# A change to a kernel

A Trainium2 kernel in raw Bass. Each change is traced through the code before it is run; then its result is given, and at the end why.

## The inputs

From the reference program:

~~~python
D_MODEL = 1024
BATCH = 1
SEQ = 512
DEPTH = 1
GM_WIDTH = D_MODEL // 2
GM_GROUPS = 8
GM_CHUNK = 128
DIL_PAIRS = ((128, 1), (512, 4), (2048, 16))
N_DIL = len(DIL_PAIRS)
HEADS_PER_GROUP = 8
HEAD_DIM = 64
ATT_WIDTH = HEADS_PER_GROUP * HEAD_DIM
N_ATT_HEADS = N_DIL * HEADS_PER_GROUP
ATT_BLOCK = 128
NEG_INF = -1e30
REL_BUCKETS = 32
REL_MAX_EXACT = 16
REL_MAX_DIST = 2048
N_EXPERTS = 32
TOP_K = 4
D_EXPERT = D_MODEL
SWIGLU_LIMIT = 7.0
SWIGLU_ALPHA = 1.702
MOE_BLOCK = 128
DN_ALPHA = (2 * DEPTH) ** 0.25
DN_BETA = (8 * DEPTH) ** -0.25
LN_EPS = 1e-5
UV_COLS = 2 * GM_WIDTH
QKV_COLS = N_DIL * 3 * ATT_WIDTH
GATE_COLS = 2 * D_MODEL
IN_COLS = UV_COLS + QKV_COLS + GATE_COLS
_first_inputs = first_inputs
_narrow_inputs = first_inputs
GRID_W = 64
CTX_LEN = 256
M_HEADS = 4
M_DH = 128
M_W = M_HEADS * M_DH
M_CHUNK = 128
CONV_W = 3
N_GATES = 4 * M_HEADS
A_HEADS = 8
A_KV = 2
A_REP = A_HEADS // A_KV
A_DH = 64
A_W = A_HEADS * A_DH
A_KVW = A_KV * A_DH
Q_BLOCK = 128
def setup_inputs(seed=0):
    out = dict(first_inputs(seed))
    for name, value in second_inputs(seed + 1).items():
        if name != "x":
            out[name + "_2"] = value
    return out
def setup_inputs(seed=0):
    import zlib
    import numpy as np
    out = dict(_drawn_inputs(seed))
    spreads = {}
    factors = {'conv_b_2': 64.0, 'mh_norm_w_2': 3.776}
    for name, (base, spread) in spreads.items():
        noise = np.random.default_rng([zlib.crc32(name.encode()), seed]).standard_normal(out[name].shape)
        drawn = base * np.exp(spread * noise) if base else spread * noise
        out[name] = __import__('jax').numpy.asarray(drawn.astype(out[name].dtype))
    for name, factor in factors.items():
        out[name] = (out[name] * factor).astype(out[name].dtype)
    return out
~~~

## The kernel

This version passes the check below. Parts that the changes do not touch are left out, as marked.

~~~python
from contextlib import ExitStack
import numpy as np
import concourse.bass as bass
from concourse import mybir
ALU = mybir.AluOpType
ACT = mybir.ActivationFunctionType
F32 = mybir.dt.float32
I32 = mybir.dt.int32
U32 = mybir.dt.uint32
AX_X = mybir.AxisListType.X
P = 128
T = 512
NT = T // P
D = 1024
KD = D // P
W = 512
# ... lines 17 to 23 left out
AH, DH = 8, 64
# ... lines 25 to 30 left out
NBLK = T * TOPK // BLK + NE - 1
LIMIT, SWIGLU = 7.0, 1.702
TC = 256
NTC = TC // P
# ... lines 35 to 46 left out
def build(nc, A, K, out, dram):
    with ExitStack() as ctx:
        def sb(name, shape, dt=F32, c=ctx):
            return c.enter_context(nc.sbuf_tensor(name, shape, dt))
        ident = sb("ident", [P, P])
# ... lines 52 to 54 left out
        ps = ctx.enter_context(nc.psum_tensor("ps", [P, 8, W], F32))
# ... lines 56 to 58 left out
        with ExitStack() as early:
            wt = sb("wt", [P, NUNIT, 2, D], c=early)
            s_w = [nc.alloc_semaphore(f"e_w{u}") for u in range(NUNIT)]
            with ExitStack() as first:
# ... lines 63 to 65 left out
                gB = flat[:, 0:KD * T].rearrange("p (f t) -> p f t", f=KD)
                mT = flat[:, 6 * D:6 * D + KD * T].rearrange("p (f t) -> p f t", f=KD)
                yT = sb("yT", [P, 2, NT, T], c=first)
                hT = sb("hT", [P, KD, T], c=first)
                s_wb = [nc.alloc_semaphore(f"g_wb{u}") for u in range(2)]
                first_mix(nc, A, K, dram, ident, tri, mod, x, ps, yT, hT, qkv, ring, mT, gB, s_wb)
                end_stage(nc)
                first_merge(nc, A, K, dram, ident, tri, mod, x, ps, yT, hT, ring, mT, gB, blocks, pos, w4, wt, s_w, s_wb)
                end_stage(nc)
            s_modc, s_cx = (nc.alloc_semaphore(f"p_{n}") for n in ("modc", "cx"))
            experts(nc, A, K, dram, ident, mod, ps, blocks, wt, s_w, s_modc, s_cx)
# ... lines 77 to 79 left out
        with ExitStack() as second:
            flat = uv[:, :, :, :].rearrange("p n a d -> p (n a d)")
            TA, NA = T + TC, NT + NTC
            ends = [0]
            for n in (8 * TA, NA * MH * (MD + 1), (NA + NT) * MH * MD, NA * 784):
                ends.append(ends[-1] + n)
            parts = [flat[:, a:b] for a, b in zip(ends, ends[1:])]
            S = dict(ct=parts[0], va=parts[1].rearrange("p (t h c) -> p t h c", t=NA, h=MH), ko=parts[2],
                     zr=parts[3].rearrange("p (t c) -> p t c", t=NA), bg=sb("bg", [P, 16], c=second), flat=flat)
# ... lines 89 to 91 left out
            second_project(nc, A, K, dram, ident, mod, x, ps, S, mix, pos, w4, s_modc, s_cx)
            end_stage(nc)
            s_wout = [nc.alloc_semaphore(f"q_wout{u}") for u in range(2)]
            second_heads(nc, A, K, dram, ident, tri, mod, ps, S, mix, s_wout)
            end_stage(nc)
        route_peer(nc, A, K, dram, ident, tri, mod, x, ps, mix, out, uv, s_wout)
def first_mix(nc, A, K, dram, ident, tri, mod, x, ps, yT, hT, qkv, ring, mT, gB, s_wb):
# ... lines 99 to 118 left out
    with ExitStack() as ctx:
        def sb(name, shape, dt=F32):
            return ctx.enter_context(nc.sbuf_tensor(name, shape, dt))
        def sem(name):
            return take(nc, "f_" + name)
        with ExitStack() as ctx2:
# ... lines 125 to 223 left out
            def natural_rows(g, t):
                if g == 0:
                    return [(slice(0, P), dram["o"][g, t * P:(t + 1) * P, :])]
                rows = dram["o"][g].rearrange("(i r) c -> r i c", r=DIL[g])
                if g == 1:
                    return [(slice(0, P), rows[t])]
                return [(slice(32 * a, 32 * a + 32), rows[4 * t + a]) for a in range(4)]
# ... lines 231 to 235 left out
            with nc.Block() as block:
                @block.sync
                def _(sp):
# ... lines 239 to 251 left out
                    for v, name in enumerate(("c", "c_2", "c_ctx_2")):
                        sp.dma_start(cc[:, v, :], A[name].rearrange("(k p) -> p k", p=P), allow_slow_non_contiguous=True).then_inc(s_c, 16)
                    sp.dma_start(x[:, :, :], A["x"].rearrange("(t p) d -> p t d", p=P)).then_inc(s_x, 16)
                    for u in range(4):
                        k0 = 0
                        for part in head[u]:
                            kn = part.shape[1]
                            sp.dma_start(part, A["w_ada_units"][u].rearrange("p (k w) -> p k w", k=KD)[:, k0:k0 + kn, :]
                                         ).then_inc(s_head[u], 16)
                            k0 += kn
# ... lines 262 to 281 left out
                    for n, name in enumerate(names):
# ... lines 283 to 316 left out
                def _(pool):
                    pool.dma_start(mod[:, 0:MT], A["b_ada"].unsqueeze(0)[:, 0:MT].broadcast_to([P, MT])).then_inc(s_b1, 16)
                    pool.dma_start(ident[:, :], K["ident"]).then_inc(s_const, 16)
# ... lines 320 to 347 left out
                    for kind, (g, at) in enumerate(((0, 255), (0, 127), (1, 255))):
# ... lines 349 to 361 left out
                def _(pe):
# ... lines 363 to 371 left out
                    for g in range(GG):
                        last = nc.tensor.transpose(ps[:, 6 + g // 4, (g % 4) * P:(g % 4 + 1) * P], wsr[:, g, :], ident[:, :])
# ... lines 374 to 384 left out
                    for t in range(NT):
                        pe.wait_ge(s_h, t + 1)
                        for b in range(2):
                            if 2 * t + b >= 2:
                                pe.wait_ge(s_hT, 2 * t + b - 1)
                            for k in range(4):
                                last = nc.tensor.transpose(ps[:, b, k * P:(k + 1) * P],
                                                           h[:, t % 2, (4 * b + k) * P:(4 * b + k + 1) * P], ident[:, :])
# ... lines 393 to 421 left out
                    def gating(t):
# ... lines 423 to 433 left out
                        for c in range(4):
                            last = nc.tensor.transpose(ps[:, 5, c * P:(c + 1) * P], ya[:, t % 2, c * P:(c + 1) * P], ident[:, :])
                        last.then_inc(s_yat, 1)
                    def attention(n):
# ... lines 438 to 457 left out
                        for b in range(1 + back):
                            for hh in range(AH):
                                last = nc.tensor.transpose(ps[:, 4 + 2 * b + hh // 4, (hh % 4) * P:(hh % 4 + 1) * P],
                                                           L[:, hh, b * P:(b + 1) * P], ident[:, :])
# ... lines 462 to 493 left out
                    for t in range(NT):
# ... lines 495 to 499 left out
                        for c in range(4):
                            last = nc.tensor.transpose(ps[:, 4 + t % 2, c * P:(c + 1) * P], yb[:, t % 2, c * P:(c + 1) * P], ident[:, :])
                        last.then_inc(s_ybt, 1)
                @block.scalar
                def _(act):
# ... lines 505 to 510 left out
                    for m in range(2 * NT):
                        act.wait_ge(s_ht, m + 1)
                        t, b = m // 2, m % 2
                        nc.scalar.copy(hT[:, 4 * b:4 * b + 4, t * P:(t + 1) * P],
                                       ps[:, b, :].rearrange("p (k q) -> p k q", k=4)).then_inc(s_hT, 1)
                    def evacuate(m):
# ... lines 517 to 541 left out
                        elif name[0] == "V":
                            act.copy(qkv[:, g % 2, 2, j, :], src).then_inc(s_free, 1)
# ... lines 544 to 546 left out
                        else:
                            dst = qkv[:, g % 2, 0 if name[0] == "q" else 1, j, :]
                            act.copy(dst.rearrange("p (r i) -> p r i", r=DIL[g]), permuted(src, g)).then_inc(s_free, 1)
# ... lines 550 to 564 left out
                    for t in range(NT):
                        act.wait_ge(s_yat, t + 1)
                        act.copy(yT[:, 0, :, t * P:(t + 1) * P], ps[:, 5, :].rearrange("p (c q) -> p c q", c=4)).then_inc(s_yaT, 1)
# ... lines 568 to 574 left out
                    for t in range(NT):
# ... lines 576 to 580 left out
                        act.copy(yT[:, 1, :, t * P:(t + 1) * P], ps[:, 4 + t % 2, :].rearrange("p (c q) -> p c q", c=4)).then_inc(s_ybT, 1)
                @block.vector
                def _(dve):
# ... lines 584 to 598 left out
                    def accumulate(u):
                        outs = late[u][2]
                        for q in range(4):
                            dve.wait_ge(s_quarter[q], 16 * (u + 1))
                            for kk in range(2):
                                k = 2 * q + kk
                                for o, (v, _) in enumerate(outs):
# ... lines 606 to 682 left out
                    for n in range(12):
# ... lines 684 to 701 left out
                        for i, src in enumerate((mx, den[:, n % 2, :])):
# ... lines 703 to 749 left out
def first_merge(nc, A, K, dram, ident, tri, mod, x, ps, yT, hT, ring, mT, gB, blocks, pos, w4, wt, s_w, s_wb):
    PAD = 16
    with ExitStack() as ctx:
        def sb(name, shape, dt=F32):
            return ctx.enter_context(nc.sbuf_tensor("g_" + name, shape, dt))
        def sem(name):
            return take(nc, "g_" + name)
# ... lines 757 to 763 left out
        thr = sb("thr", [P, T // BLK])
# ... lines 765 to 771 left out
        full = sb("full", [P, NE, T // BLK])
# ... lines 773 to 786 left out
        with nc.Block() as block:
# ... lines 788 to 815 left out
            def _(pe):
# ... lines 817 to 832 left out
                def logits(t):
                    pe.wait_ge(s_h2, t + 1)
                    for b in range(2):
                        for k in range(4):
                            last = nc.tensor.transpose(ps[:, 2 * t + b, k * P:(k + 1) * P],
                                                       h2[:, t, (4 * b + k) * P:(4 * b + k + 1) * P], ident[:, :])
# ... lines 839 to 868 left out
            def _(act):
# ... lines 870 to 873 left out
                def keep(t):
                    for b in range(2):
                        act.wait_ge(s_turn, 2 * t + b + 1)
                        act.copy(h2T[:, 4 * b:4 * b + 4, t * P:(t + 1) * P],
# ... lines 878 to 890 left out
            def _(dve):
# ... lines 892 to 934 left out
                link(dve.tensor_scalar(thr[:, :], iot[:, 0:T // BLK], float(BLK), None, ALU.mult))
# ... lines 936 to 947 left out
                link(dve.tensor_tensor(full[:, :, :], cnt[:, 0, :].unsqueeze(2).broadcast_to([P, NE, T // BLK]),
                                       thr[:, :].unsqueeze(1).broadcast_to([P, NE, T // BLK]), ALU.is_gt))
# ... lines 950 to 973 left out
def experts(nc, A, K, dram, ident, mod, ps, blocks, wt, s_w, s_modc, s_cx):
    with ExitStack() as ctx:
        def sb(name, shape, dt=F32):
            return ctx.enter_context(nc.sbuf_tensor("e_" + name, shape, dt))
        def sem(name):
            return take(nc, "e_" + name)
# ... lines 980 to 995 left out
        s_at, s_aT, s_y, s_out, s_dve, s_go = (sem(n) for n in ("at", "aTs", "y", "out", "dve", "go"))
# ... lines 997 to 999 left out
        with nc.Block() as block:
# ... lines 1001 to 1047 left out
            def _(pe):
                def turn(dst, src, done):
                    for k in range(4):
                        last = nc.tensor.transpose(ps[:, dst, k * P:(k + 1) * P], src[:, k * P:(k + 1) * P], ident[:, :])
# ... lines 1052 to 1072 left out
                def down(i, e):
                    pe.wait_ge(s_y, i + 1)
                    pe.wait_ge(s_aT, i + 1)
# ... lines 1076 to 1087 left out
                with pe.Fori(0, (NBLK - 1) // 2) as pair:
                    for b in (1, 0):
                        i = pair * 2 + (2 - b)
                        with pe.If(i < nb):
# ... lines 1092 to 1095 left out
                            turn(AT, ut, s_at)
# ... lines 1097 to 1102 left out
                turn(AT, ut, s_at)
                down(nb - 1, last)
            @block.scalar
            def _(act):
                def keep(dst, at, turned, i, kept):
                    act.wait_ge(turned, i + 1)
                    nc.scalar.copy(dst, ps[:, at, :].rearrange("p (k q) -> p k q", k=4)).then_inc(kept, 1)
# ... lines 1110 to 1126 left out
                with act.Fori(0, (NBLK - 1) // 2) as pair:
                    for b in (1, 0):
                        i = pair * 2 + (2 - b)
                        with act.If(i < nb):
                            keep(aT[:, :, :], AT, s_at, i - 1, s_aT)
# ... lines 1132 to 1137 left out
                keep(aT[:, :, :], AT, s_at, nb - 1, s_aT)
# ... lines 1139 to 1192 left out
def second_project(nc, A, K, dram, ident, mod, x, ps, S, mix, pos, w4, s_modc, s_cx):
    NSLOT, NBANK = 3, 6
    TA = T + TC
# ... lines 1196 to 1207 left out
    last_of = [max(m for m, o in enumerate(outputs) if o[0] == n) for n in range(len(units))]
    seen = [sum(units[i][1] == units[n][1] for i in range(n + 1)) for n in range(len(units))]
    O_FIRST = len(outputs) - NT
    with ExitStack() as ctx:
        def sb(name, shape, dt=F32):
            return ctx.enter_context(nc.sbuf_tensor("p_" + name, shape, dt))
        def sem(name):
            return take(nc, "p_" + name)
        ring = sb("ring", [P, NSLOT, KD, W])
        hT = sb("hT", [P, KD, T])
# ... lines 1218 to 1241 left out
        with nc.Block() as block:
            @block.sync
            def _(sp):
                rows = dram["modr"].rearrange("r w -> (r w)").unsqueeze(0)
                def weights(n):
                    (c0, width), slot = units[n]
                    sp.dma_start(ring[:, slot, :, 0:width], A["w_in_2"].rearrange("(k p) n -> p k n", p=P)[:, :, c0:c0 + width]
# ... lines 1249 to 1255 left out
                for n in range(2, len(units)):
# ... lines 1257 to 1259 left out
                    else:
                        before = max(i for i in range(n) if units[i][1] == units[n][1])
                        sp.wait_ge(s_full, (last_of[before] if before not in (3, 4) else max(
                            m for m, o in enumerate(outputs) if o[0] == before)) + 1)
# ... lines 1264 to 1286 left out
            def _(pe):
                def turn(i):
                    pe.wait_ge(s_h, i + 1)
                    for b in range(2):
# ... lines 1291 to 1293 left out
                        for k in range(4):
                            last = nc.tensor.transpose(ps[:, NBANK + b, k * P:(k + 1) * P],
                                                       h[:, i % 2, (4 * b + k) * P:(4 * b + k + 1) * P], ident[:, :])
# ... lines 1297 to 1331 left out
                for t in range(NT + NTC):
                    if t >= 2:
                        pe.wait_ge(s_kc, t - 1)
                    for hh in range(MH):
                        last = nc.tensor.transpose(ps[:, NBANK + t % 2, hh * P:(hh + 1) * P], ct[:, 4 + hh, t * P:(t + 1) * P], ident[:, :])
# ... lines 1337 to 1340 left out
            def _(act):
# ... lines 1342 to 1349 left out
                def keep(i):
                    dst, t = (hTc, i) if i < NTC else (hT, i - NTC)
                    for b in range(2):
                        act.wait_ge(s_ht, 2 * i + b + 1)
                        act.copy(dst[:, 4 * b:4 * b + 4, t * P:(t + 1) * P],
# ... lines 1355 to 1358 left out
                def evacuate(m):
# ... lines 1360 to 1363 left out
                    if kind == "r":
                        at = 512 if units[n][0] == R1 else 0
                        act.copy(S["zr"][:, j, at:at + width], src[:, 0:width]).then_inc(s_free, 1)
                    elif kind == "v":
                        act.copy(S["va"][:, j, :, 0:MD], src.rearrange("p (h c) -> p h c", h=MH)).then_inc(s_free, 1)
                    elif kind == "o":
                        act.activation(S["om"][:, j, :], src, ACT.Sigmoid).then_inc(s_free, 1)
                    else:
                        c = 4 * (n - 3) + j
                        if a:
                            act.copy(ct[:, c, T:], src[:, 0:TC]).then_inc(s_free, 1)
# ... lines 1375 to 1379 left out
                        act.copy(zp[:, c % 2, 1:T + 1], src[:, 0:T]).then_inc(s_free, 1)
                        act.wait_ge(s_free, c + 7)
                        act.copy(zp[:, c % 2, T + 3:T + 3 + TC], ct[:, c, T:]).then_inc(s_zp, 1)
# ... lines 1383 to 1410 left out
                for t in range(NT + NTC):
                    act.wait_ge(s_kt, t + 1)
                    act.copy(S["kt"][:, t], ps[:, NBANK + t % 2, :].rearrange("p (h c) -> p h c", h=MH)).then_inc(s_kc, 1)
# ... lines 1414 to 1416 left out
            def _(dve):
# ... lines 1418 to 1452 left out
                for c in range(8):
                    dve.wait_ge(s_zp, c + 1)
                    for a in range(2):
                        o, z0, n = (ct[:, c, T:], T + 2, TC) if a else (ct[:, c, 0:T], 0, T)
# ... lines 1457 to 1464 left out
def second_heads(nc, A, K, dram, ident, tri, mod, ps, S, mix, s_wout):
    AHEADS, AKV, REP = 8, 2, 4
    TA = T + TC
    NA = NT + NTC
    NSTEP = NA
    steps = [(NT + s, NT + NTC - 1 - s) for s in range(NTC)] + [(s, NT - 1 - s) for s in range(NT)]
    with ExitStack() as ctx:
        def sb(name, shape, dt=F32):
            return ctx.enter_context(nc.sbuf_tensor("h_" + name, shape, dt))
        def sem(name):
            return take(nc, "h_" + name)
        ct = S["ct"].rearrange("p (f t) -> p f t", f=8)
        zr, va, kt, om = S["zr"], S["va"], S["kt"], S["om"]
        negm = sb("negm", [P, 2, P])
        bg = S["bg"]
        gt = sb("gt", [P, NA, 16])
        lf = sb("lf", [P, 2, NA, MH])
        le = sb("le", [P, 2, NA, MH])
        lgd = sb("lgd", [P, 8, P])
        sT = sb("sT", [P, 8, P])
        num = sb("num", [P, 2, 8, MD + 1])
        CT = sb("CT", [P, 8, MD + 1])
        ab = sb("ab", [P, NSTEP, 2, 8])
        aa = sb("aa", [P, NSTEP, 8])
        mx = sb("mx", [P, NSTEP, 8])
        mr = sb("mr", [P, NSTEP, 8])
        ek = sb("ek", [P, 2, NSTEP, 8])
        ms = sb("ms", [P, NT, 8])
        nbias = sb("nbias", [P, NT, 8])
        eq = sb("eq", [P, 2, NT, 8])
        wsc = sb("wsc", [P, NT, 8])
        den = sb("den", [P, 8])
        mh = sb("mh", [P, MH * MD])
        st = sb("st", [P, NT, MH, 6])
        mv = sb("mv", [P, NT * MH, 2])
        rs = sb("rs", [P, NT * MH])
        hm = mix[:, :, 0:MH * MD]
        rope = sb("rope", [P, NT, 2, 2, 16])
        qn = sb("qn", [P, 2, DH])
        sq = sb("sq", [P, NA, 10 * DH])
        rq = sb("rq", [P, NA, 10])
        qr = sb("qr", [P, NT, REP, AKV, DH])
        kr = sb("kr", [P, NA, AKV, DH])
        rt = sb("rt", [P, 4, 4, 2, 16])
        qT = sb("qT", [P, REP, T])
        kT = sb("kT", [P, TA])
        kw = qT[:, :, :].rearrange("p r t -> p (r t)").rearrange("p (b u s) -> p b u s", b=2, u=8)
        kf = kt[:, :, :, :].rearrange("p t h c -> p (t h c)")
        PAIRS2 = NT * REP
        pr = kf.rearrange("p (b g k) -> p b g k", b=2, g=AKV)
        pT = sq[:, :, :].rearrange("p t c -> p (t c)")[:, 0:2 * AKV * TA].rearrange("p (b j q) -> p b j q", b=2, j=AKV * NA)
        mxq = sb("mxq", [P, 2, AKV])
        dn = sb("dn", [P, 2, AKV])
        rd = sb("rd", [P, 2, AKV])
        s_load, s_dve, s_abs, s_lf1, s_one, s_lf2, s_lf = (sem(n) for n in ("load", "dve", "abs", "lf1", "one", "lf2", "lf"))
        s_cum, s_aa, s_ab, s_ar, s_ek, s_xk, s_eq, s_xq, s_wsc = (sem(n) for n in (
            "cum", "aa", "ab", "ar", "ek", "xk", "eq", "xq", "wsc"))
        s_d, s_sc, s_s, s_st, s_sT, s_nm, s_ns, s_na, s_kw, s_kv, s_C, s_fin = (sem(n) for n in (
# ... lines 1523 to 1528 stand in the diff
        def logs(c):
            return lgd[:, :, :] if c == 0 else sq[:, :, :].rearrange("p t c -> p (t c)")[:, (c - 1) * 8 * P:c * 8 * P].rearrange(
                "p (u s) -> p u s", u=8)
        def spread(i):
            return ps[:, 2 - 2 * (i % 2):4 - 2 * (i % 2), :]
        def three(base, b):
            n = min(3, 8 - 3 * b)
            return slice(3 * b, 3 * b + n), ps[:, base + b, 0:n * (MD + 1)].rearrange("p (u c) -> p u c", u=n)
        def both(n):
            return ps[:, 3 * (n % 2):3 * (n % 2) + 3, :].rearrange("p a b -> p (a b)")
        def sums_at(u, base):
            return ps[:, base + u // 3, (u % 3) * (MD + 1):(u % 3 + 1) * (MD + 1)]
        with nc.Block() as block:
            @block.sync
            def _(sp):
                sp.dma_start(negm[:, :, :], K["negm"]).then_inc(s_load, 16)
                sp.dma_start(mh[:, :], A["mh_norm_w_2"].unsqueeze(0).broadcast_to([P, MH * MD])).then_inc(s_load, 16)
                sp.dma_start(rope[:, :, :, :, :], K["rope"]).then_inc(s_load, 16)
                sp.dma_start(qn[:, 0, :], A["q_norm_w_2"].unsqueeze(0).broadcast_to([P, DH])).then_inc(s_load, 16)
                sp.dma_start(qn[:, 1, :], A["k_norm_w_2"].unsqueeze(0).broadcast_to([P, DH])).then_inc(s_load, 16)
                sp.wait_ge(s_nm, 2 * NT)
                for u in range(2):
                    sp.dma_start(S["flat"][:, u * KD * W:(u + 1) * KD * W], A["w_out_2_units"][u]).then_inc(s_wout[u], 16)
            @block.gpsimd
            def _(pool):
                count = [0]
                def link(ins):
                    count[0] += 1
                    ins.then_inc(s_pool, 1)
                    pool.wait_ge(s_pool, count[0])
                pool.wait_ge(s_load, 16 * 5)
                pool.wait_ge(s_rr, 1)
                for t in range(NA):
                    for a, (h0, n) in enumerate(((0, AHEADS), (AHEADS, AKV))):
                        if t >= NT and a == 0:
                            continue
                        src = zr[:, t, 16 + h0 * DH:16 + (h0 + n) * DH].rearrange("p (h c) -> p h c", h=n)
                        link(pool.tensor_tensor(src, src, rq[:, t, h0:h0 + n].unsqueeze(2).broadcast_to([P, n, DH]), ALU.mult))
                        dst = src if t < NT else kr[:, t]
                        link(pool.tensor_tensor(dst, src, qn[:, a, :].unsqueeze(1).broadcast_to([P, n, DH]), ALU.mult))
                for t in range(NT):
                    for grp in range(3):
                        n = REP if grp < 2 else AKV
                        c0 = 16 + grp * REP * DH
                        v = zr[:, t, c0:c0 + n * DH].rearrange("p (h a z c) -> p z h a c", h=n, a=2, z=2)
                        o = (qr[:, t, :, grp, :] if grp < 2 else kr[:, t]).rearrange("p h (a z c) -> p z h a c", a=2, z=2)
                        cos, sin = (rope[:, t, z].unsqueeze(1).broadcast_to([P, n, 2, 16]) for z in range(2))
                        for j, (z, w) in enumerate(((0, cos), (1, sin), (0, sin), (1, cos))):
# ... lines 1577 to 1582 left out
                for t in range(NT):
                    at = hm[:, t, :].rearrange("p (h c) -> p h c", h=MH)
                    four = slice(t * MH, (t + 1) * MH)
# ... lines 1586 to 1590 left out
            def _(pe):
                def spreads(i):
                    if i >= 2:
                        pe.wait_ge(s_ar, i - 1)
                    for u in range(8):
                        last = nc.tensor.matmul(spread(i)[:, u // 4, (u % 4) * P:(u % 4 + 1) * P],
                                                aa[:, i, u:u + 1].broadcast_to([P, P]), ident[:, :], start=True, stop=True)
                    last.then_inc(s_ab, 1)
                def products(i):
                    for d, hh in units():
                        t = steps[i][d]
                        last = nc.tensor.matmul(ps[:, d, hh * P:(hh + 1) * P], ct[:, hh, t * P:(t + 1) * P],
                                                ct[:, MH + hh, t * P:(t + 1) * P], start=True, stop=True)
                    last.then_inc(s_sc, 1)
                def states(i):
                    pe.wait_ge(s_kw, i + 1)
                    for u, (d, hh) in enumerate(units()):
                        last = nc.tensor.matmul(sums_at(u, 5), kw[:, i % 2, u, :], va[:, steps[i][d], hh, :], start=True, stop=True)
                    last.then_inc(s_kv, 1)
                pe.wait_ge(s_lf, 1)
                for d in range(2):
                    nc.tensor.matmul(ps[:, 0, d * NA * MH:(d + 1) * NA * MH], tri[:, 1 + d, :],
                                     lf[:, d].rearrange("p t h -> p (t h)"), start=True, stop=True)
                nc.tensor.matmul(ps[:, 0, 2 * NA * MH:4 * NA * MH], tri[:, 3, :], lf[:, :, :, :].rearrange("p d t h -> p (d t h)"),
                                 start=True, stop=True).then_inc(s_cum, 1)
                pe.wait_ge(s_aa, 1)
                for i in range(4):
                    spreads(i)
                states(0)
                spreads(4)
                spreads(5)
                pe.wait_ge(s_C, 1)
                states(1)
                pe.wait_ge(s_ar, NSTEP)
                products(NTC)
                for i in range(NTC, NSTEP):
                    c = i - NTC
                    pe.wait_ge(s_C, i)
                    for u, (d, hh) in enumerate(units()):
                        t = steps[i][d]
                        last = nc.tensor.matmul(sums_at(u, 5), ct[:, hh, t * P:(t + 1) * P], CT[:, u, :], start=True, stop=True)
                    last.then_inc(s_nm, 1)
                    pe.wait_ge(s_s, c + 1)
                    for u in range(8):
                        last = nc.tensor.transpose(ps[:, u // 4, (u % 4) * P:(u % 4 + 1) * P], logs(c)[:, u, :], ident[:, :])
                    last.then_inc(s_st, 1)
                    if i + 1 < NSTEP:
                        pe.wait_ge(s_ns, c + 1)
                        states(i)
                    pe.wait_ge(s_sT, c + 1)
                    if c >= 1:
                        pe.wait_ge(s_na, c)
                    for u, (d, hh) in enumerate(units()):
                        last = nc.tensor.matmul(sums_at(u, 2), sT[:, u, :], va[:, steps[i][d], hh, :], start=True, stop=True)
                    last.then_inc(s_nm, 1)
                    if i + 1 < NSTEP:
# ... lines 1647 to 1681 stand in the diff
                        for g in range(AKV):
                            last = nc.tensor.matmul(ps[g * DH:(g + 1) * DH, 6 + t % 2, r * P:(r + 1) * P],
                                                    zr[:, j, 656 + g * DH:656 + (g + 1) * DH], pT[:, n % 2, g * NA + j, :],
                                                    start=(j == 0), stop=(j == NA - 1))
                            if j == NA - 1:
                                last.then_inc(s_ao, 1)
                scores(0)
                scores(1)
                for n in range(PAIRS2):
                    turn(n)
                    if n >= 1:
                        attend(n - 1)
                    if n + 2 < PAIRS2:
                        scores(n + 2)
                attend(PAIRS2 - 1)
            @block.scalar
            def _(act):
                act.wait_ge(s_abs, 1)
                act.activation(lf[:, :, :, :], lf[:, :, :, :], ACT.Exp, scale=-1.0).then_inc(s_lf1, 1)
                act.wait_ge(s_one, 1)
                act.activation(lf[:, :, :, :], lf[:, :, :, :], ACT.Ln).then_inc(s_lf2, 1)
                def weighted(i):
                    if i >= 2:
                        act.wait_ge(s_kv, i - 1)
                    for u, (d, hh) in enumerate(units()):
                        last = act.activation(kw[:, i % 2, u, :], kt[:, steps[i][d], hh, :], ACT.Copy, scale=ek[:, 0, i, u:u + 1])
                    last.then_inc(s_kw, 1)
                def decays(c):
                    for u in range(8):
                        last = act.activation(logs(c)[:, u, :], logs(c)[:, u, :], ACT.Exp, bias=nbias[:, c, u:u + 1])
                    last.then_inc(s_d, 1)
                act.activation(sq[:, :, :], zr[:, :, 16:16 + 10 * DH], ACT.Square).then_inc(s_sq, 1)
                act.wait_ge(s_rq, 1)
                act.activation(rq[:, :, :], rq[:, :, :], ACT.Sqrt).then_inc(s_sd, 1)
                act.wait_ge(s_ek, 1)
                act.activation(ek[:, :, 0:NTC, :], ek[:, :, 0:NTC, :], ACT.Exp).then_inc(s_xk, 1)
                act.wait_ge(s_xk, 1)
                weighted(0)
                weighted(1)
                act.wait_ge(s_ek, 2)
                act.activation(ek[:, :, NTC:, :], ek[:, :, NTC:, :], ACT.Exp).then_inc(s_xk, 1)
                act.wait_ge(s_eq, 1)
                act.activation(eq[:, :, :, :], eq[:, :, :, :], ACT.Exp).then_inc(s_xq, 1)
                decays(0)
                act.wait_ge(s_xk, 2)
                weighted(2)
                act.wait_ge(s_wsc, 1)
                for c in range(NT):
                    i = NTC + c
                    act.wait_ge(s_nm, 2 * c + 1)
                    if c >= 2:
                        act.wait_ge(s_fin, c - 1)
                    for u in range(8):
                        last = act.activation(num[:, c % 2, u, :], sums_at(u, 5), ACT.Copy, scale=wsc[:, c, u:u + 1])
                    last.then_inc(s_ns, 1)
                    act.wait_ge(s_st, c + 1)
                    act.copy(sT[:, :, :].rearrange("p (a b) s -> p a (b s)", a=2), ps[:, 0:2, :]).then_inc(s_sT, 1)
                    if c + 1 < NT:
                        decays(c + 1)
# ... lines 1741 to 1753 stand in the diff
                                              bias=mxq[:, n % 2, g:g + 1], accum_out=dn[:, n % 2, g:g + 1])
                    last.then_inc(s_ae, 1)
                exponentials(0)
                for n in range(PAIRS2):
                    if n == 2:
                        act.wait_ge(s_var, 1)
                        act.activation(rs[:, :], rs[:, :], ACT.Sqrt).then_inc(s_sd, 1)
                    act.wait_ge(s_rd, n + 1)
                    act.wait_ge(s_ae, n + 1)
                    for g in range(AKV):
                        last = act.activation(pr[:, n % 2, g, :], pr[:, n % 2, g, :], ACT.Copy, scale=rd[:, n % 2, g:g + 1])
                    last.then_inc(s_ap, 1)
                    if n + 1 < PAIRS2:
                        exponentials(n + 1)
            @block.vector
            def _(dve):
                count = [0]
                def link(ins):
                    count[0] += 1
                    ins.then_inc(s_dve, 1)
                    dve.wait_ge(s_dve, count[0])
                link(dve.tensor_tensor(gt[:, :, :], zr[:, :, 0:16], bg[:, :].unsqueeze(1).broadcast_to([P, NA, 16]), ALU.add))
                gv = gt[:, :, :].rearrange("p t (d a h) -> p t d a h", d=2, a=2)
                for d in range(2):
                    last = dve.tensor_scalar(lf[:, d], gv[:, :, d, 1, :], -1.0, None, ALU.mult)
                link(last)
                for d in range(2):
                    last = dve.tensor_tensor(lf[:, d], lf[:, d], gv[:, :, d, 1, :], ALU.max)
                last.then_inc(s_abs, 1)
                for d in range(2):
                    link(dve.tensor_scalar(le[:, d], gv[:, :, d, 1, :], 0.0, None, ALU.min))
                dve.wait_ge(s_lf1, 1)
                dve.tensor_scalar(lf[:, :, :, :], lf[:, :, :, :], 1.0, None, ALU.add).then_inc(s_one, 1)
                dve.wait_ge(s_lf2, 1)
                dve.tensor_tensor(lf[:, :, :, :], le[:, :, :, :], lf[:, :, :, :], ALU.subtract).then_inc(s_lf, 1)
                link(dve.memset(mr[:, 0, :], 0.0))
                dve.wait_ge(s_cum, 1)
                cum = ps[:, 0, 0:4 * NA * MH].rearrange("p (a d t h) -> p a d t h", a=2, d=2, t=NA)
                for i0, t0, n in ((0, NT, NTC), (NTC, 0, NT)):
                    dve.tensor_copy(ab[:, i0:i0 + n, :, 0:4].rearrange("p i a h -> p a i h"), cum[:, :, 0, t0:t0 + n, :])
                for i in range(NSTEP):
                    last = dve.tensor_copy(ab[:, i, :, 4:8], cum[:, :, 1, steps[i][1], :])
                link(last)
                for i0, t0, n in ((0, NT, NTC), (NTC, 0, NT)):
                    dve.tensor_tensor(aa[:, i0:i0 + n, 0:4], gv[:, t0:t0 + n, 0, 0, :], ab[:, i0:i0 + n, 0, 0:4], ALU.subtract)
                for i in range(NSTEP):
                    last = dve.tensor_tensor(aa[:, i, 4:8], gv[:, steps[i][1], 1, 0, :], ab[:, i, 0, 4:8], ALU.subtract)
                last.then_inc(s_aa, 1)
                dve.wait_ge(s_aa, 1)
# ... lines 1803 to 1858 left out
                def outcome(c):
# ... lines 1860 to 1865 left out
                    for d in range(2):
                        u4 = slice(4 * d, 4 * d + 4)
                        dst = hm[:, tiles[d], :].rearrange("p (h c) -> p h c", h=MH)
                        last = dve.tensor_tensor(dst if c < 2 else n[:, u4, 0:MD], n[:, u4, 0:MD],
                                                 den[:, u4].unsqueeze(2).broadcast_to([P, 4, MD]), ALU.mult)
                    last.then_inc(s_fin, 1)
                    if c >= 2:
                        dve.wait_ge(s_fin, c + 1)
                        for d in range(2):
                            dst = hm[:, tiles[d], :].rearrange("p (h c) -> p h c", h=MH)
                            last = dve.tensor_tensor(dst, dst, n[:, 4 * d:4 * d + 4, 0:MD], ALU.add)
                        link(last)
                        for t in tiles:
                            for hh in range(MH):
                                last = dve.bn_stats(st[:, t, hh, :], hm[:, t, hh * MD:(hh + 1) * MD])
                        link(last)
                decayed(0)
                for c in range(NT):
                    i = NTC + c
                    if i + 1 < NSTEP:
                        dve.wait_ge(s_xk, 2)
                        state(i)
                    dve.wait_ge(s_ns, c + 1)
                    dve.wait_ge(s_nm, 2 * c + 2)
                    for b in range(3):
                        at, src = three(2, b)
                        last = dve.tensor_tensor(num[:, c % 2, at, :], num[:, c % 2, at, :], src, ALU.add)
                    last.then_inc(s_na, 1)
                    if c + 1 < NT:
                        decayed(c + 1)
                    outcome(c)
                for n in range(NT * MH):
                    last = dve.bn_aggr(mv[:, n, :], st[:, n // MH, n % MH, :])
                link(last)
                dve.tensor_scalar(rs[:, :], mv[:, :, 1], LN_EPS, None, ALU.add).then_inc(s_var, 1)
                def maximum(n):
                    dve.wait_ge(s_as, 2 * n + 2)
                    if n >= 2:
                        dve.wait_ge(s_ae, n - 1)
                    m = mxq[:, n % 2, :]
                    link(dve.tensor_reduce(m, both(n).rearrange("p (g k) -> p g k", g=AKV), AX_X, ALU.max))
                    dve.tensor_scalar(m, m, -(DH ** -0.5), None, ALU.mult).then_inc(s_am, 1)
                def denominators(n):
                    dve.wait_ge(s_ae, n + 1)
                    if n >= 2:
                        dve.wait_ge(s_ap, n - 1)
                    dve.reciprocal(rd[:, n % 2, :], dn[:, n % 2, :]).then_inc(s_rd, 1)
                def outputs(t):
                    dve.wait_ge(s_ao, 2 * REP * (t + 1))
                    dve.tensor_copy(mix[:, t, MH * MD:], ps[:, 6 + t % 2, :]).then_inc(s_av, 1)
                maximum(0)
# ... lines 1917 to 1926 stand in the diff
                        maximum(n + 2)
                    if n == 3:
                        dve.wait_ge(s_sd, 2)
                        dve.reciprocal(rs[:, :], rs[:, :]).then_inc(s_rs, 1)
                    if n % REP == 1 and n > REP:
                        outputs(n // REP - 1)
                outputs(NT - 1)
NUNIT = 12
FIRST = NBLK + 1
ORDER = (0, 2, 1, 3)
def route_peer(nc, A, K, dram, ident, tri, mod, x, ps, mix, out, uv, s_wout):
    BATCH = PK
    NBATCH = NT * PH
    NR, ND, G = NRING, 8, 4
    TOTAL = NBATCH * BATCH
    HW = 2 * NK
    KEYS, WOUT = 5, 6
    SHIFT = NR - WOUT
    with ExitStack() as ctx:
        def sb(name, shape, dt=F32):
            return ctx.enter_context(nc.sbuf_tensor("q_" + name, shape, dt))
        def sem(name):
            return take(nc, "q_" + name)
        hT = sb("hT", [P, KD, T])
        wq = sb("wq", [P, 2, KD, HW])
        keysT = sb("keysT", [P, 2 * PH, NK])
        qT = sb("qT", [P, 2, T])
        sc = sb("sc", [P, 2, NT, 2, NK])
        ysum = sb("ysum", [P, 2, D])
        picks = sb("picks", [P, TOTAL], I32)
        ap = sb("ap", [P, 2, BATCH])
        w = sb("w", [P, 2, BATCH])
        spare = sb("dg", [P, ND // 2, P])
        small = sb("small", [P, 64])
        gt = sb("gt", [P, 4, BATCH])
        gs = sb("gs", [P, 4])
        gr = sb("gr", [P, 2])
        v16 = sb("v16", [P, 2, PK])
        i16 = sb("i16", [P, 2, PK], U32)
        i16f = sb("i16f", [P, 2, PK])
        cand = sb("cand", [P, PK * PK])
        oneh = sb("oneh", [P, 2, PK, PK])
        t16 = sb("t16", [P, PK])
        p16 = sb("p16", [P, PK], U32)
        ij = sb("ij", [P, 2, PK], U32)
        ijf = sb("ijf", [P, 2, PK])
        iot = sb("iota", [P, PK])
        TAKEN.extend(s_wout)
# ... lines 1975 to 1987 left out
        s_keys, s_ln1, s_ln2, s_tm, s_tT, s_kt, s_kT = (sem(n) for n in ("keys", "ln1", "ln2", "tm", "tT", "kt", "kT"))
# ... lines 1989 to 2018 left out
        with nc.Block() as block:
# ... lines 2020 to 2039 left out
            def _(pool):
                gain, shift, both = mod[:, 4 * D:5 * D], mod[:, 3 * D:4 * D], mod[:, D:2 * D]
                pool.wait_ge(s_ln1, 32)
                pool.tensor_tensor(both, ln1[:, 1, :], gain, ALU.mult).then_inc(s_aff, 1)
                pool.wait_ge(s_aff, 1)
                pool.tensor_tensor(gain, gain, ln1[:, 0, :], ALU.mult).then_inc(s_aff, 1)
                pool.tensor_tensor(shift, shift, both, ALU.add).then_inc(s_aff, 1)
# ... lines 2047 to 2060 left out
            def _(pe):
# ... lines 2062 to 2068 left out
                def first_queries(i):
# ... lines 2070 to 2073 left out
                    for b in range(2):
                        for k in range(4):
                            last = nc.tensor.transpose(ps[:, bank(i) + b, k * P:(k + 1) * P],
                                                       mix[:, t, (4 * b + k) * P:(4 * b + k + 1) * P], ident[:, :])
# ... lines 2078 to 2087 left out
                    for c in range(2):
                        last = nc.tensor.matmul(ps[:, bank(i) + 1, c * NK:(c + 1) * NK], qT[:, c, t * P:(t + 1) * P], keysT[:, c, :],
# ... lines 2090 to 2100 left out
                def scores(h):
                    pe.wait_ge(s_qe, q_done(h, 1))
                    for i, t in enumerate(ORDER):
                        for c in range(2):
                            last = nc.tensor.matmul(ps[:, 6 + i // 2, (2 * (i % 2) + c) * NK:(2 * (i % 2) + c + 1) * NK],
                                                    qT[:, c, t * P:(t + 1) * P], keysT[:, 2 * h + c, :], start=True, stop=True)
                    last.then_inc(s_sc, 1)
                for i in range(NT):
                    for k in range(4):
                        last = nc.tensor.transpose(ps[:, i, k * P:(k + 1) * P], mix[:, ORDER[i], k * P:(k + 1) * P], ident[:, :])
# ... lines 2111 to 2115 left out
                for c in range(2 * PH):
                    last = nc.tensor.transpose(ps[:, 4 + c // 4, (c % 4) * P:(c % 4 + 1) * P], keys[:, c, :], ident[:, :])
# ... lines 2118 to 2150 left out
            def _(act):
                def keep(m):
# ... lines 2153 to 2156 left out
                    act.copy(hT[:, 4 * b:4 * b + 4, t * P:(t + 1) * P], src.rearrange("p (k q) -> p k q", k=4)).then_inc(s_tT, 1)
# ... lines 2158 to 2161 left out
                def first_queries(i):
# ... lines 2163 to 2166 left out
                    act.copy(qT[:, :, t * P:(t + 1) * P], ps[:, bank(i), 0:2 * P].rearrange("p (c q) -> p c q", c=2)).then_inc(s_qe, 1)
                    act.wait_ge(s_sc, i + 1)
                    act.copy(sc[:, 0, i].rearrange("p c k -> p (c k)"), ps[:, bank(i) + 1, 0:2 * NK]).then_inc(s_se, 1)
                def queries(h, c):
                    act.wait_ge(s_q, q_done(h, c))
                    act.wait_ge(s_sc, scores_done(h - 1))
                    act.copy(qT[:, c, :], ps[:, 6 + c, :]).then_inc(s_qe, 1)
                def scores(h):
# ... lines 2175 to 2177 left out
                    act.copy(sc[:, h % 2].rearrange("p (a i) c k -> p a (i c k)", a=2), ps[:, 6:8, :]).then_inc(s_se, 1)
# ... lines 2179 to 2184 left out
                act.copy(keysT[:, :, :].rearrange("p (a b) k -> p a (b k)", a=4), ps[:, 4:8, :]).then_inc(s_kT, 1)
# ... lines 2186 to 2189 left out
                for k in range(NBATCH):
# ... lines 2191 to 2193 left out
                    for g, (j0, size) in enumerate(groups(k)):
# ... lines 2195 to 2198 left out
                        for j in range(j0, j0 + size):
# ... lines 2200 to 2202 left out
                            act.activation(dg(n), ident[:, :], ACT.Copy, scale=w[:, k % 2, j:j + 1]).then_inc(s_dg, 1)
# ... lines 2204 to 2229 left out
            def _(dve):
# ... lines 2231 to 2337 left out
                def weights(k, g):
# ... lines 2339 to 2346 left out
                    four = slice(j0, j0 + size)
# ... lines 2348 to 2441 left out
def constants():
    i = np.arange(P)
    ident = np.eye(P, dtype=np.float32)
    before = (i[:, None] < i[None, :]).astype(np.float32)
# ... lines 2446 to 2449 left out
    for g, r in enumerate(DIL):
# ... lines 2451 to 2465 left out
    tk = np.arange(T).reshape(NT, P).T
# ... lines 2467 to 2471 left out
    return dict(sel=sel, negm=negm, rope=rope, ident=ident, tri=tri, buckets=buckets, iota=iota, zeros=zeros)
SCRATCH = dict(xs=[(NBLK + 2) * BLK, D], modr=[24, W], o=[3, T, OW], line=[3, AH, LINE], lines=[P, 3, AH, LINE])
FLAT = {"x": (T, D), "ctx_2": (TC, D), "peer_uv": (NK * NK, 2 * D)}
def kernel(**inputs):
# ... lines 2476 to 2499 left out
    out = nc.dram_tensor("out", [T, D], F32, kind="ExternalOutput").ap()
    build(nc, A, K, out, dram)
    r = run_bass_kernel_spmd(nc, [arrays], core_ids=[0])
    return r.results[0]["out"].reshape(1, T, D)
~~~

## The check

Each version is built for the chip and then run in the instruction-level simulator with its race detector on. The run must end, and the outputs must be finite and agree with the reference within bounds. A version can fail by a data race, a semaphore race, a deadlock, NaN or inf, wrong values, a read of memory that it has not written, or a refusal by the build. The simulator fills memory that was never written with NaN and refuses most reads of bytes that still belong to an earlier tile. The race detector takes semaphore waits and drains, with what follows from them, as order. Queue order serves between TensorE's matmuls and transposes, except in the row-tile case below; on another engine it does not order a compute instruction's write after an earlier compute instruction's read, whatever the distance. It also counts as data races, when nothing orders them, two engines on one PSUM bank and 32-partition quadrant, reads included; two matmuls from different row tiles of one tiling mode into one bank and quadrant; and two Pool instructions in which different Q7 cores both read or both write the same 16 partitions, the cores being counted from each operand's start partition. A wait on an engine's compute instruction covers its earlier compute instructions. Most reads of SBUF or PSUM bytes last written under another tensor's name are refused, padding included.

## Change 1, to the kernel above

~~~diff
--- before.py
+++ after.py
@@ -1523,6 +1523,7 @@
             "d", "sc", "s", "st", "sTs", "nm", "ns", "na", "kw", "kv", "C", "fin"))
         s_var, s_sd, s_sq, s_rq, s_rr, s_pool = (sem(n) for n in ("var", "sd", "sq", "rq", "rr", "pool"))
         s_qk, s_tq, s_qT, s_rs = sem("qk"), sem("tq"), sem("qTs"), sem("rs")
+        s_lone = sem("lone")
         s_as, s_am, s_ae, s_rd, s_ap, s_at, s_aT, s_ao, s_av = (sem(n) for n in ("as", "am", "ae", "rd", "ap", "at", "aTs", "ao", "av"))
         def units():
             return [(d, hh) for d in range(2) for hh in range(MH)]
@@ -1647,35 +1648,42 @@
                         products(i + 1)
                 pe.wait_ge(s_na, NT)
                 pe.wait_ge(s_qk, 1)
+                for t in range(NA):
+                    last = nc.tensor.transpose(ps[:, 4 + t // 4, (t % 4) * P:(t % 4 + 1) * P], kr[:, t].rearrange("p g c -> p (g c)"), ident[:, :])
+                last.then_inc(s_tq, 1)
                 for r in range(REP):
                     for t in range(NT):
                         last = nc.tensor.transpose(ps[:, r, t * P:(t + 1) * P], qr[:, t, r].rearrange("p g c -> p (g c)"), ident[:, :])
-                for t in range(NA):
-                    last = nc.tensor.transpose(ps[:, 4 + t // 4, (t % 4) * P:(t % 4 + 1) * P], kr[:, t].rearrange("p g c -> p (g c)"), ident[:, :])
-                last.then_inc(s_tq, 1)
-                pe.wait_ge(s_qT, 1)
+                    if r in (0, REP - 1):
+                        last.then_inc(s_tq, 1)
                 def scores(n):
                     t, r = n // REP, n % REP
-                    if n >= 2:
-                        pe.wait_ge(s_aT, n - 1)
-                    for g, c0, k0, nk in ((0, 0, 0, 512), (1, 1024, 256, 512), (0, 512, 512, 256), (1, 768, 0, 256)):
+                    if n <= 1:
+                        pe.wait_ge(s_qT, n + 1)
+                    for g, c0, k0, nk in ((1, 768, 0, 256), (0, 0, 0, 512), (1, 1024, 256, 512), (0, 512, 512, 256)):
                         rows = slice(g * DH, (g + 1) * DH)
-                        if (g, nk) == (1, 256):
-                            pe.wait_ge(s_as, 2 * n + 1)
+                        if n >= 2 and (g, nk) == (1, 256):
+                            pe.wait_ge(s_aT, 2 * (n - 2) + 1)
+                        if n >= 2 and (g, nk) == (1, 512):
+                            pe.wait_ge(s_aT, 2 * (n - 2) + 2)
+                        if (g, nk) == (0, 256):
+                            pe.wait_ge(s_lone, n + 1)
                         last = nc.tensor.matmul(both(n)[:, c0:c0 + nk], qT[rows, r, t * P:(t + 1) * P], kT[rows, k0:k0 + nk],
                                                 start=True, stop=True)
-                        if nk == 256:
+                        if (g, nk) == (1, 256):
+                            last.then_inc(s_lone, 1)
+                        if (g, nk) in ((1, 512), (0, 256)):
                             last.then_inc(s_as, 1)
                 def turn(n):
                     pe.wait_ge(s_ap, n + 1)
-                    for g in range(AKV):
-                        for j in range(NA):
-                            at = (g * NA + j) * P
-                            last = nc.tensor.transpose(both(n)[:, at:at + P], pr[:, n % 2, g, j * P:(j + 1) * P], ident[:, :])
-                    last.then_inc(s_at, 1)
+                    for m in range(AKV * NA):
+                        g, j = m // NA, m % NA
+                        last = nc.tensor.transpose(both(n)[:, m * P:(m + 1) * P], pr[:, n % 2, g, j * P:(j + 1) * P], ident[:, :])
+                        if m in (2 * W // P - 1, AKV * NA - 1):
+                            last.then_inc(s_at, 1)
                 def attend(n):
                     t, r = n // REP, n % REP
-                    pe.wait_ge(s_aT, n + 1)
+                    pe.wait_ge(s_aT, 2 * n + 2)
                     if r == 0 and t >= 2:
                         pe.wait_ge(s_av, t - 1)
                     for j in range(NA):
@@ -1741,13 +1749,16 @@
                     if i + 2 < NSTEP:
                         weighted(i + 1)
                 act.wait_ge(s_tq, 1)
-                act.copy(qT[:, :, :], ps[:, 0:4, :])
                 act.copy(kT[:, 0:T], ps[:, 4, :])
-                act.copy(kT[:, T:], ps[:, 5, 0:TC]).then_inc(s_qT, 1)
+                act.copy(kT[:, T:], ps[:, 5, 0:TC])
+                act.wait_ge(s_tq, 2)
+                act.copy(qT[:, 0, :], ps[:, 0, :]).then_inc(s_qT, 1)
+                act.wait_ge(s_tq, 3)
+                act.copy(qT[:, 1:, :], ps[:, 1:4, :]).then_inc(s_qT, 1)
                 def exponentials(n):
                     act.wait_ge(s_am, n + 1)
                     if n >= 2:
-                        act.wait_ge(s_at, n - 1)
+                        act.wait_ge(s_at, 2 * (n - 2) + 2)
                         act.wait_ge(s_rd, n - 1)
                     for g in range(AKV):
                         last = act.activation(pr[:, n % 2, g, :], both(n)[:, g * TA:(g + 1) * TA], ACT.Exp, scale=DH ** -0.5,
@@ -1917,10 +1928,11 @@
                 maximum(1)
                 denominators(0)
                 for n in range(PAIRS2):
-                    dve.wait_ge(s_at, n + 1)
                     if n >= 2:
                         dve.wait_ge(s_ao, 2 * (n - 1))
-                    dve.tensor_copy(pT[:, n % 2].rearrange("p j q -> p (j q)"), both(n)).then_inc(s_aT, 1)
+                    for m, c in enumerate((slice(0, 2 * W), slice(2 * W, 3 * W))):
+                        dve.wait_ge(s_at, 2 * n + m + 1)
+                        dve.tensor_copy(pT[:, n % 2].rearrange("p j q -> p (j q)")[:, c], both(n)[:, c]).then_inc(s_aT, 1)
                     if n + 1 < PAIRS2:
                         denominators(n + 1)
                     if n + 2 < PAIRS2:
~~~

### Trace

1. The hunks in the diff's order.
   - A semaphore `s_lone` is added.
   - PE prologue: the `kr` transposes (banks 4 and 5) move before the `qr` transposes (banks 0 to 3). `s_tq` now counts three times: after `kr`, after r=0 and after r=3. The wait `s_qT` 1 is removed here.
   - `scores`: waits `s_qT` n+1 for n<=1. The order of the four matmuls changes, `s_lone` orders the pair in the middle bank, and the `s_aT` waits are split in two.
   - `turn`: `s_at` counts twice per pair, after transposes 7 and 11.
   - `attend`: waits `s_aT` 2n+2.
   - Scalar: the `kT` copies come first, then `qT[:, 0]` with `s_qT`, then `qT[:, 1:]` with `s_qT`. `exponentials` waits `s_at` 2(n-2)+2.
   - Vector: the `pT` copy is split into banks 0 and 1, then bank 2, of the triple.

2. Geometry. `both(n)` is `ps[:, 3 * (n % 2):3 * (n % 2) + 3, :]`, flattened to 1536 columns. `both(0)` is banks 0, 1, 2 and `both(1)` is banks 3, 4, 5. Columns 0 to 511 are the first bank, 512 to 1023 the second and 1024 to 1535 the third. The matmul (1, 768, 0, 256) therefore fills columns 256 to 511 of the second bank, and (0, 512, 512, 256) fills columns 0 to 255 of that same bank.

3. Do the moved `kr` transposes meet earlier readers of banks 4 and 5? The waits `s_na` NT and `s_qk` 1 stay in front. The DVE signals `s_na` after its reads through `three(2, b)`, banks 2 to 4, and after waiting `s_ns`, which follows ScalarE's reads of banks 5 to 7. The early readers of banks 0 and 1 are covered by `s_sT`, which PE waited on inside the loop. The move is closed by `pe.wait_ge(s_na, NT)`.

4. Values of `s_tq`: 1 after six `kr` transposes, 2 after r=0's four, 3 after r=3's four. ScalarE waits 1 before the `kT` copies from banks 4 and 5, 2 before the copy of bank 0, and 3 before the copy of banks 1 to 3. While ScalarE reads bank 4, 5 or 0, PE's remaining transposes are in other banks. For the transposes alone, writes and reads are ordered.

5. What does `s_qT` 1 cover? The scalar lines are
   `act.copy(qT[:, 0, :], ps[:, 0, :]).then_inc(s_qT, 1)`, then
   `act.wait_ge(s_tq, 3)`, then
   `act.copy(qT[:, 1:, :], ps[:, 1:4, :]).then_inc(s_qT, 1)`.
   Value 1 says that `kT` and the r=0 row of `qT` are stored and that banks 4, 5 and 0 have been read. It says nothing of banks 1, 2 and 3, which the second copy reads afterwards.

6. Run `scores(0)`: t=0, r=0, and PE waits `s_qT` 1. Its operands `qT[rows, 0, 0:128]` and `kT` are ready, so the reads are right. Its first output is (1, 768, 0, 256), which is bank 1, columns 256 to 511. That is the bank holding the transposed queries of r=1. Next come bank 0, then (1, 1024, 256, 512) into bank 2, where r=2's queries stand, and then bank 1 again.
   Does anything between hold PE until ScalarE has read banks 1 and 2? For n=0 the `s_aT` waits are skipped because they need n >= 2. `s_lone` 1 comes from PE itself. The `s_qT` 2 wait belongs to `scores(1)`, which follows. Nothing closes it.

7. Does the other direction order the pair? ScalarE's second copy waits `s_tq` 3, an increment on the last `qr` transpose, which PE issues before `scores(0)`. That makes the copy follow the transposes, not precede the matmuls. The copy of banks 1 to 3 and the matmuls of `scores(0)` into banks 1 and 2 are therefore unordered on every schedule. The matmuls write all 128 partitions, so all four quadrants of both banks are shared. The PSUM page of the Trainium skill states that a TensorE write and a ScalarE read in one bank and quadrant at the same time raise a collision, whether or not the columns are the same. Here the columns do overlap: bank 1's r=1 queries would be overwritten by scores before being stored in `qT`.

8. `scores(1)` waits `s_qT` 2, after the copy of banks 1 to 3, and writes banks 3 to 5. That one is closed.

9. The new order of the row tiles: g=0 uses rows 0 to 63 and g=1 rows 64 to 127, and the two meet only in the middle bank. (1, 256) increments `s_lone`, and (0, 256) waits `s_lone` n+1. Trip 0 waits 1 and the last, n=15, waits 16. This is closed, with one increment per trip by one engine.
   `s_as` still counts two per trip, on (1, 512) and the final (0, 256). The vector wait 2n+2 is met only by the final matmul, which covers the earlier ones.

10. Reuse of `both(n)` for n=2: (1, 256) waits `s_aT` 1, when the vector's copy of banks 0 and 1 is done. Bank 0 is covered by it too. (1, 512) into bank 2 waits `s_aT` 2. For n=15 the waits are 27 and 28, the two increments of trip 13. Closed.

11. Split of `turn`: 2*512/128-1 = 7, so the first `s_at` follows transposes 0 to 7, exactly banks 0 and 1. DVE waits 2n+1 and reads those, then 2n+2 for bank 2. PE meanwhile writes only bank 2. `attend` needs 2n+2, all of `pT`. At n=2 `exponentials` waits `s_at` 2, so `turn(0)` has finished reading `pr`. All counts agree, with 32 increments over 16 pairs.

12. Is there a cycle? `scores(n+2)` waits for `s_aT` of trip n, which DVE gives after `s_at` from `turn(n)` and `s_ao` 2(n-1) from `attend(n-2)`. Both are issued earlier on PE. No deadlock appears.

13. Weighing: the two-step hand-over of `qT` releases `scores(0)` into banks 1 and 2 while ScalarE's `ps[:, 1:4, :]` read is still unordered with it. This is certain on every schedule, at the first pair. Wrong queries for r=1 and r=2 could follow, but the race stands ahead of any comparison of values. The forecast is a data race with a PSUM bank conflict.

Verdict before the run: it fails with a data race (chance of passing: 3 in 100).

### Result

The version failed with a data race.

~~~text
PsumBankConflict: PSUM bank conflict (core 0): Activation READ(ps) and the earlier PE WRITE(ps) both use PSUM bank 1, partitions 0-31, and nothing orders them: the earlier instruction is PE instruction #4617 and engine Activation is only synchronized with PE instructions through #4616.
Prior Instruction I-5948 :  PE Matmult wait:S[h_qTs]>=1 out=[dt.float32@ps_set+768:[[4096, 128], [1, 256]]] in=[dt.float32@h_kT_set+49152:[[768, 64], [1, 256]], dt.float32@h_qT_set+131072:[[2048, 64], [1, 128]]] start_tensor_calc=True stop_tensor_calc=True tile_size=(64, 128) tile_position=(64, 0)  update:S[h_lone]++1
Current Instruction I-6620 : ACT TensorCopy wait:S[h_tq]>=3 out=[dt.float32@h_qT_set+512:[[2048, 128], [1, 1536]]] in=[dt.float32@ps_set+512:[[4096, 128], [1, 1536]]]  update:S[h_qTs]++1
~~~

## Trying a fix

Steps 6 and 7 found it: PE I-5948, waiting only for `S[h_qTs]>=1`, writes bank 1 beside Activation I-6620, which reads `ps_set+512`. A repair must separate their banks or order them. Moving r=1, 2, 3 to banks 3, 6, 7 keeps the early first scores.

~~~diff
--- before.py
+++ after.py
@@ -1654,5 +1654,5 @@
                 for r in range(REP):
                     for t in range(NT):
-                        last = nc.tensor.transpose(ps[:, r, t * P:(t + 1) * P], qr[:, t, r].rearrange("p g c -> p (g c)"), ident[:, :])
+                        last = nc.tensor.transpose(ps[:, (0, 3, 6, 7)[r], t * P:(t + 1) * P], qr[:, t, r].rearrange("p g c -> p (g c)"), ident[:, :])
                     if r in (0, REP - 1):
                         last.then_inc(s_tq, 1)
@@ -1755,5 +1755,6 @@
                 act.copy(qT[:, 0, :], ps[:, 0, :]).then_inc(s_qT, 1)
                 act.wait_ge(s_tq, 3)
-                act.copy(qT[:, 1:, :], ps[:, 1:4, :]).then_inc(s_qT, 1)
+                act.copy(qT[:, 1, :], ps[:, 3, :])
+                act.copy(qT[:, 2:, :], ps[:, 6:8, :]).then_inc(s_qT, 1)
                 def exponentials(n):
                     act.wait_ge(s_am, n + 1)
~~~

`scores(0)` fills banks 0, 1 and 2; only bank 0 holds queries, and `s_qT` 1 covers its read. `scores(1)` and every `attend` follow `s_qT` 2, which covers the reads of banks 3, 6 and 7. Earlier reads of those banks are closed by `s_na` NT, through `s_ns` for 6 and 7. Counts are unchanged. The remaining risk is a second fault in the split `turn`, the row-tile order or a left-out line. Chance of passing: 90 in 100.

The patched version passed the check.

The run confirms that the three bank moves clear the conflict and that outputs stay within bounds; the patched version was not run on a chip. The patch cures the fault and keeps the early `scores(0)`, adding no wait; it costs one more ScalarE copy, since banks 3, 6 and 7 are not contiguous. Waiting for `s_qT` 2 before `scores(0)` would also mend it, but give up its overlap with the second hand-over. The added hunks of change 1 were not tested singly.

## Why change 1 failed

The deciding rule is that of the Trainium skill's PSUM page: TensorE writes and ScalarE reads in one bank and quadrant have to be kept apart, or readers mostly get wrong data. In the kernel before the change one `s_qT` increment followed all the copies, which protected the same banks.

On a chip. The two accesses could collide on silicon too; r=1 queries could also be overwritten before being stored.

The trace in hindsight. Steps 5 to 7 decided it, and their facts hold in the run: the increment that released the first scores did not cover every bank they write. The pass of the patched version, which keeps the `s_lone`, `s_aT` and `s_at` lines, bears out for the simulator the orders that steps 9 to 12 call closed. The wrong queries feared in step 7 were not shown, since the run stopped at the race.

To carry over. When one hand-over of a PSUM region is split into two increments, list which banks each value shows to have been read, and compare them with every bank that the first released matmuls write, not only with the operands they read.
